# PSUM hand-back waits in the projection and mixer-output matmul loops, and zeroing of the delta state folded into constant loading

A Trainium2 kernel in raw Bass, reviewed for correctness before it was run.

## The reference

~~~python
import math
import jax, jax.numpy as jnp
from jax import lax
import numpy as np
D_MODEL = 1024
BATCH = 1
SEQ = 1024
DEPTH = 1
DEC_BATCH = 8
DEC_SEQ = 8
PAST_LEN = 4096
PAGE_SIZE = 128
ATT_HEADS = 8
N_KV_HEADS = 2
HEAD_DIM = 64
ATT_WIDTH = ATT_HEADS * HEAD_DIM
ROPE_THETA = 500000.0
IDX_HEADS = 8
IDX_DIM = 64
TOPK_MAX = 256
Q_BLOCK = 128
GDN_HEADS = 4
GDN_DK = 128
GDN_DV = 128
GDN_WIDTH = GDN_HEADS * GDN_DV
GDN_CONV_DIM = 2 * GDN_HEADS * GDN_DK + GDN_WIDTH
CONV_K = 4
GDN_CHUNK = 64
MIX_WIDTH = ATT_WIDTH + GDN_WIDTH
D_FF = 2816
LN_EPS = 1e-5
NORM_EPS = 1e-6
DEEP_ALPHA = (2 * DEPTH) ** 0.25
DEEP_BETA = (8 * DEPTH) ** -0.25
SPLITS = (ATT_WIDTH, N_KV_HEADS * HEAD_DIM, N_KV_HEADS * HEAD_DIM, IDX_HEADS * IDX_DIM, IDX_DIM, IDX_HEADS,
          GDN_CONV_DIM, GDN_WIDTH, GDN_HEADS, GDN_HEADS)
IN_WIDTH = sum(SPLITS)
SPLIT_POINTS = tuple(int(s) for s in np.cumsum(SPLITS)[:-1])
kernel_name = 'dsa_gdn_macaron_deepnorm_step'
def layer_norm(x, g, b):
    xf = x.astype(jnp.float32)
    mu = jnp.mean(xf, -1, keepdims=True)
    var = jnp.mean(jnp.square(xf - mu), -1, keepdims=True)
    return ((xf - mu) * lax.rsqrt(var + LN_EPS) * g.astype(jnp.float32) + b.astype(jnp.float32)).astype(x.dtype)
def swiglu(x, w_gate, w_up, w_down):
    return (jax.nn.silu(x @ w_gate) * (x @ w_up)) @ w_down
def ffn_half_step(x, w_gate, w_up, w_down, g, b):
    return layer_norm(DEEP_ALPHA * x + 0.5 * swiglu(x, w_gate, w_up, w_down), g, b)
def mixer_residual(x, att, gdn, w_o, g, b):
    return layer_norm(DEEP_ALPHA * x + jnp.concatenate([att, gdn], -1) @ w_o, g, b)
def rope_partial(x, pos):
    d_rot = x.shape[-1] // 4
    half = d_rot // 2
    inv_freq = ROPE_THETA ** (-jnp.arange(half, dtype=jnp.float32) / half)
    ang = pos.astype(jnp.float32)[:, None] * inv_freq[None, :]
    cos = jnp.cos(ang)[None, :, None, :]
    sin = jnp.sin(ang)[None, :, None, :]
    xr = x[..., :d_rot].astype(jnp.float32)
    x1, x2 = xr[..., :half], xr[..., half:]
    rot = jnp.concatenate([x1 * cos - x2 * sin, x2 * cos + x1 * sin], -1).astype(x.dtype)
    return jnp.concatenate([rot, x[..., d_rot:]], -1)
def mix_projection(h, w_in, pos):
    B, T, _ = h.shape
    q, k, v, qi, ki, wi, qkv, z, b_g, a_g = jnp.split(h @ w_in, SPLIT_POINTS, axis=-1)
    q = rope_partial(q.reshape(B, T, ATT_HEADS, HEAD_DIM), pos)
    k = rope_partial(k.reshape(B, T, N_KV_HEADS, HEAD_DIM), pos)
    v = v.reshape(B, T, N_KV_HEADS, HEAD_DIM)
    qi = rope_partial(qi.reshape(B, T, IDX_HEADS, IDX_DIM), pos)
    ki = rope_partial(ki.reshape(B, T, 1, IDX_DIM), pos)[:, :, 0]
    wi = wi * IDX_HEADS ** -0.5
    return q, k, v, qi, ki, wi, qkv, z, b_g, a_g
def indexer_scores(qi, wi, ki):
    s = jnp.einsum('bqhd,bld->bqhl', qi.astype(jnp.float32), ki.astype(jnp.float32)) * IDX_DIM ** -0.5
    return jnp.einsum('bqhl,bqh->bql', jax.nn.relu(s), wi.astype(jnp.float32))
def sparse_attend(q, ks, vs, valid):
    B, Q, H, d = q.shape
    G = H // N_KV_HEADS
    qg = q.reshape(B, Q, N_KV_HEADS, G, d).astype(jnp.float32)
    s = jnp.einsum('bqkgd,bqnkd->bqkgn', qg, ks.astype(jnp.float32)) * d ** -0.5
    p = jax.nn.softmax(jnp.where(valid[:, :, None, None, :], s, -jnp.inf), axis=-1)
    o = jnp.einsum('bqkgn,bqnkd->bqkgd', p, vs.astype(jnp.float32))
    return o.reshape(B, Q, H * d).astype(q.dtype)
def dsa_prompt(q, k, v, qi, ki, wi):
    B, S = q.shape[:2]
    nblk = S // Q_BLOCK
    ksel = min(TOPK_MAX, S // 4)
    key_pos = jnp.arange(S)
    bidx = jnp.arange(B)[:, None, None]
    def blocks(a):
        return jnp.swapaxes(a.reshape((B, nblk, Q_BLOCK) + a.shape[2:]), 0, 1)
    def attend_block(args):
        q_b, qi_b, wi_b, pos_b = args
        score = indexer_scores(qi_b, wi_b, ki)
        score = jnp.where(key_pos[None, None, :] <= pos_b[None, :, None], score, -jnp.inf)
        _, idx = lax.top_k(score, ksel)
        return sparse_attend(q_b, k[bidx, idx], v[bidx, idx], idx <= pos_b[None, :, None])
    out = lax.map(attend_block, (blocks(q), blocks(qi), blocks(wi), key_pos.reshape(nblk, Q_BLOCK)))
    return jnp.swapaxes(out, 0, 1).reshape(B, S, ATT_WIDTH)
def dsa_sample(q, k, v, qi, ki, wi, cache_k, cache_v, cache_kidx, page_table, layer):
    B, T = q.shape[:2]
    page = cache_k.shape[2]
    past = page_table.shape[1] * page
    L = past + T
    ksel = min(TOPK_MAX, L // 4)
    ki_past = cache_kidx[layer, page_table].reshape(B, past, IDX_DIM)
    ki_all = jnp.concatenate([ki_past, ki.astype(ki_past.dtype)], 1)
    pos_q = past + jnp.arange(T)
    score = indexer_scores(qi, wi, ki_all)
    score = jnp.where(jnp.arange(L)[None, None, :] <= pos_q[None, :, None], score, -jnp.inf)
    _, idx = lax.top_k(score, ksel)
    bidx = jnp.arange(B)[:, None, None]
    from_past = (idx < past)[..., None, None]
    pidx = jnp.minimum(idx, past - 1)
    phys = page_table[bidx, pidx // page]
    off = pidx % page
    nidx = jnp.clip(idx - past, 0, T - 1)
    ks = jnp.where(from_past, cache_k[layer, phys, off], k[bidx, nidx].astype(cache_k.dtype))
    vs = jnp.where(from_past, cache_v[layer, phys, off], v[bidx, nidx].astype(cache_v.dtype))
    return sparse_attend(q, ks, vs, idx <= pos_q[None, :, None])
def l2norm(x):
    xf = x.astype(jnp.float32)
    return xf * lax.rsqrt(jnp.sum(jnp.square(xf), -1, keepdims=True) + NORM_EPS)
def gated_delta_chunked(q, k, v, g, beta, s0):
    B, T, H, dk = q.shape
    dv = v.shape[-1]
    C = GDN_CHUNK
    n = -(-T // C)
    pad = n * C - T
    def to_chunks(a):
        a = jnp.pad(a.astype(jnp.float32), [(0, 0), (0, pad)] + [(0, 0)] * (a.ndim - 2))
        return jnp.swapaxes(jnp.moveaxis(a.reshape((B, n, C) + a.shape[2:]), 1, 0), 2, 3)
    qc = to_chunks(q) * dk ** -0.5
    kc, vc, gc, bc = to_chunks(k), to_chunks(v), to_chunks(g), to_chunks(beta)
    gc = jnp.cumsum(gc, -1)
    causal = jnp.tril(jnp.ones((C, C), bool))
    strict = jnp.tril(jnp.ones((C, C), bool), -1)
    decay = jnp.exp(jnp.where(causal, gc[..., :, None] - gc[..., None, :], -jnp.inf))
    kb = kc * bc[..., None]
    m = jnp.where(strict, jnp.einsum('nbhid,nbhjd->nbhij', kb, kc) * decay, 0.0)
    rhs = jnp.concatenate([vc * bc[..., None], kb * jnp.exp(gc)[..., None]], -1)
    sol = lax.linalg.triangular_solve(m + jnp.eye(C, dtype=jnp.float32), rhs,
                                      left_side=True, lower=True, unit_diagonal=True)
    u, w = sol[..., :dv], sol[..., dv:]
    qk = jnp.where(causal, jnp.einsum('nbhid,nbhjd->nbhij', qc, kc) * decay, 0.0)
    def step(S, xs):
        q_i, k_i, u_i, w_i, g_i, qk_i = xs
        v_new = u_i - jnp.einsum('bhck,bhkv->bhcv', w_i, S)
        o_i = (jnp.einsum('bhck,bhkv->bhcv', q_i * jnp.exp(g_i)[..., None], S)
               + jnp.einsum('bhij,bhjv->bhiv', qk_i, v_new))
        g_last = g_i[..., -1]
        S = (S * jnp.exp(g_last)[..., None, None]
             + jnp.einsum('bhck,bhcv->bhkv', k_i * jnp.exp(g_last[..., None] - g_i)[..., None], v_new))
        return S, o_i
    S, o = lax.scan(step, s0.astype(jnp.float32), (qc, kc, u, w, gc, qk))
    o = jnp.moveaxis(jnp.swapaxes(o, 2, 3), 0, 1).reshape(B, n * C, H, dv)[:, :T]
    return o, S
def gdn_branch(qkv, z, b_g, a_g, conv_buf, s0, conv_w, a_log, dt_bias, norm_w):
    B, T, _ = qkv.shape
    xin = jnp.concatenate([conv_buf.astype(qkv.dtype), qkv], 1)
    y = lax.conv_general_dilated(xin, conv_w[:, None, :].astype(qkv.dtype), window_strides=(1,), padding='VALID',
                                 dimension_numbers=('NWC', 'WIO', 'NWC'), feature_group_count=GDN_CONV_DIM)
    y = jax.nn.silu(y)
    nq = GDN_HEADS * GDN_DK
    q = l2norm(y[..., :nq].reshape(B, T, GDN_HEADS, GDN_DK))
    k = l2norm(y[..., nq:2 * nq].reshape(B, T, GDN_HEADS, GDN_DK))
    v = y[..., 2 * nq:].reshape(B, T, GDN_HEADS, GDN_DV)
    beta = jax.nn.sigmoid(b_g.astype(jnp.float32))
    g = -jnp.exp(a_log.astype(jnp.float32)) * jax.nn.softplus(a_g.astype(jnp.float32) + dt_bias.astype(jnp.float32))
    o, s = gated_delta_chunked(q, k, v, g, beta, s0)
    o = o * lax.rsqrt(jnp.mean(jnp.square(o), -1, keepdims=True) + NORM_EPS) * norm_w.astype(jnp.float32)
    o = o * jax.nn.silu(z.reshape(B, T, GDN_HEADS, GDN_DV).astype(jnp.float32))
    return o.reshape(B, T, GDN_WIDTH).astype(qkv.dtype), s.astype(s0.dtype), xin[:, T:]
def setup_inputs(seed: int = 0) -> dict:
    key = jax.random.key(seed)
    ks = jax.random.split(key, 32)
    f32 = jnp.float32
    n_pages = PAST_LEN // PAGE_SIZE
    n_pool = (DEC_BATCH * n_pages * 5) // 4
    def nrm(k, shape, scale):
        return jax.random.normal(k, shape, f32) * scale
    def gain(k, n):
        return 1.0 + 0.02 * jax.random.normal(k, (DEPTH, n), f32)
    def bias(k, n):
        return 0.02 * jax.random.normal(k, (DEPTH, n), f32)
    dt = jnp.exp(jax.random.uniform(ks[14], (DEPTH, GDN_HEADS), f32, math.log(1e-3), math.log(1e-1)))
    page_table = jax.random.permutation(ks[7], n_pool)[:DEC_BATCH * n_pages].reshape(DEC_BATCH, n_pages).astype(jnp.int32)
    return {
        'x_prompt': nrm(ks[0], (BATCH, SEQ, D_MODEL), 1.0),
        'x_sample': nrm(ks[1], (DEC_BATCH, DEC_SEQ, D_MODEL), 1.0),
        'cache_k': nrm(ks[2], (DEPTH, n_pool, PAGE_SIZE, N_KV_HEADS, HEAD_DIM), 1.0),
        'cache_v': nrm(ks[3], (DEPTH, n_pool, PAGE_SIZE, N_KV_HEADS, HEAD_DIM), 1.0),
        'cache_kidx': nrm(ks[4], (DEPTH, n_pool, PAGE_SIZE, IDX_DIM), 1.0),
        'state_gdn': nrm(ks[5], (DEPTH, DEC_BATCH, GDN_HEADS, GDN_DK, GDN_DV), 0.1),
        'state_conv': nrm(ks[6], (DEPTH, DEC_BATCH, CONV_K - 1, GDN_CONV_DIM), 1.0),
        'page_table': page_table,
        'ffn1_w_gate': nrm(ks[8], (DEPTH, D_MODEL, D_FF), D_MODEL ** -0.5),
        'ffn1_w_up': nrm(ks[9], (DEPTH, D_MODEL, D_FF), D_MODEL ** -0.5),
        'ffn1_w_down': nrm(ks[10], (DEPTH, D_FF, D_MODEL), DEEP_BETA * D_FF ** -0.5),
        'ln1_g': gain(ks[11], D_MODEL),
        'ln1_b': bias(ks[12], D_MODEL),
        'w_in': nrm(ks[13], (DEPTH, D_MODEL, IN_WIDTH), D_MODEL ** -0.5),
        'conv_w': nrm(ks[15], (DEPTH, CONV_K, GDN_CONV_DIM), CONV_K ** -0.5),
        'a_log': jnp.log(jax.random.uniform(ks[16], (DEPTH, GDN_HEADS), f32, 1.0, 16.0)),
        'dt_bias': dt + jnp.log(-jnp.expm1(-dt)),
        'gdn_norm_w': gain(ks[17], GDN_DV),
        'w_o': nrm(ks[18], (DEPTH, MIX_WIDTH, D_MODEL), DEEP_BETA * MIX_WIDTH ** -0.5),
        'ln2_g': gain(ks[19], D_MODEL),
        'ln2_b': bias(ks[20], D_MODEL),
        'ffn2_w_gate': nrm(ks[21], (DEPTH, D_MODEL, D_FF), D_MODEL ** -0.5),
        'ffn2_w_up': nrm(ks[22], (DEPTH, D_MODEL, D_FF), D_MODEL ** -0.5),
        'ffn2_w_down': nrm(ks[23], (DEPTH, D_FF, D_MODEL), DEEP_BETA * D_FF ** -0.5),
        'ln3_g': gain(ks[24], D_MODEL),
        'ln3_b': bias(ks[25], D_MODEL),
    }
def reference(x_prompt, x_sample, cache_k, cache_v, cache_kidx, state_gdn, state_conv, page_table,
              ffn1_w_gate, ffn1_w_up, ffn1_w_down, ln1_g, ln1_b, w_in, conv_w, a_log, dt_bias, gdn_norm_w,
              w_o, ln2_g, ln2_b, ffn2_w_gate, ffn2_w_up, ffn2_w_down, ln3_g, ln3_b):
    B, S, _ = x_prompt.shape
    T = x_sample.shape[1]
    past = page_table.shape[1] * cache_k.shape[2]
    pos_p = jnp.arange(S)
    pos_s = past + jnp.arange(T)
    xp, xs = x_prompt, x_sample
    kp_l, vp_l, ip_l, sp_l, cp_l = [], [], [], [], []
    ks_l, vs_l, is_l, ss_l, cs_l = [], [], [], [], []
    for l in range(DEPTH):
        xp = ffn_half_step(xp, ffn1_w_gate[l], ffn1_w_up[l], ffn1_w_down[l], ln1_g[l], ln1_b[l])
        xs = ffn_half_step(xs, ffn1_w_gate[l], ffn1_w_up[l], ffn1_w_down[l], ln1_g[l], ln1_b[l])
        q, k, v, qi, ki, wi, qkv, z, b_g, a_g = mix_projection(xp, w_in[l], pos_p)
        att = dsa_prompt(q, k, v, qi, ki, wi)
        gdn, s_new, c_new = gdn_branch(qkv, z, b_g, a_g, jnp.zeros((B, CONV_K - 1, GDN_CONV_DIM), xp.dtype),
                                       jnp.zeros((B, GDN_HEADS, GDN_DK, GDN_DV), jnp.float32),
                                       conv_w[l], a_log[l], dt_bias[l], gdn_norm_w[l])
        xp = mixer_residual(xp, att, gdn, w_o[l], ln2_g[l], ln2_b[l])
        kp_l.append(k); vp_l.append(v); ip_l.append(ki); sp_l.append(s_new); cp_l.append(c_new)
        q, k, v, qi, ki, wi, qkv, z, b_g, a_g = mix_projection(xs, w_in[l], pos_s)
        att = dsa_sample(q, k, v, qi, ki, wi, cache_k, cache_v, cache_kidx, page_table, l)
        gdn, s_new, c_new = gdn_branch(qkv, z, b_g, a_g, state_conv[l], state_gdn[l],
                                       conv_w[l], a_log[l], dt_bias[l], gdn_norm_w[l])
        xs = mixer_residual(xs, att, gdn, w_o[l], ln2_g[l], ln2_b[l])
        ks_l.append(k); vs_l.append(v); is_l.append(ki); ss_l.append(s_new); cs_l.append(c_new)
        xp = ffn_half_step(xp, ffn2_w_gate[l], ffn2_w_up[l], ffn2_w_down[l], ln3_g[l], ln3_b[l])
        xs = ffn_half_step(xs, ffn2_w_gate[l], ffn2_w_up[l], ffn2_w_down[l], ln3_g[l], ln3_b[l])
    return (xp, xs,
            jnp.stack(kp_l), jnp.stack(vp_l), jnp.stack(ip_l), jnp.stack(sp_l), jnp.stack(cp_l),
            jnp.stack(ks_l), jnp.stack(vs_l), jnp.stack(is_l), jnp.stack(ss_l), jnp.stack(cs_l))
_drawn_inputs = setup_inputs
def setup_inputs(seed=0):
    import zlib
    import numpy as np
    out = dict(_drawn_inputs(seed))
    spreads = {}
    factors = {'gdn_norm_w': 66.427,
     'ln2_g': 2.806,
     'ln2_b': 2.911,
     'ln3_g': 23.42,
     'ln3_b': 22.96,
     'cache_k': 3.589,
     'cache_v': 2.828,
     'cache_kidx': 2.955}
    for name, (base, spread) in spreads.items():
        noise = np.random.default_rng([zlib.crc32(name.encode()), seed]).standard_normal(out[name].shape)
        drawn = base * np.exp(spread * noise) if base else spread * noise
        out[name] = __import__('jax').numpy.asarray(drawn.astype(out[name].dtype))
    for name, factor in factors.items():
        out[name] = (out[name] * factor).astype(out[name].dtype)
    return out
~~~

## The kernel before

This version passed the check below.

Parts that the change does not touch are left out, as marked.

~~~python
from contextlib import ExitStack
import numpy as np
import concourse.bass as bass
from concourse import mybir
F32 = mybir.dt.float32
F32R = mybir.dt.float32r
BF16 = mybir.dt.bfloat16
I32 = mybir.dt.int32
ALU = mybir.AluOpType
ACT = mybir.ActivationFunctionType
AX = mybir.AxisListType
P = 128
D = 1024
KT = D // P
PROMPT = 1024
DEC_B, DEC_T = 8, 8
SAMPLE = DEC_B * DEC_T
NT = PROMPT + SAMPLE
SLICES = 3
SL = 364
TP = SLICES * SL
TILES = 9
D_FF = 2816
FB = D_FF // P
CHUNKS = FB // 2
ALPHA = 2.0 ** 0.25
LN_EPS = 1e-5
NORM_EPS = 1e-6
# ... lines 29 to 32 left out
class Scope:
    def __init__(self, nc, ctx, name):
        self.nc, self.ctx, self.name = nc, ctx, name
    def sb(self, name, shape, dt=F32):
        return self.ctx.enter_context(self.nc.sbuf_tensor(f"{self.name}_{name}", shape, dt))
    def ps(self, name, shape, dt=F32):
        return self.ctx.enter_context(self.nc.psum_tensor(f"{self.name}_{name}", shape, dt))
    def sem(self, name):
        return self.nc.alloc_semaphore(f"{self.name}_{name}")
# ... lines 42 to 102 left out
def ffn(nc, name, w_gate, w_up, w_down, res, x_hi, x_lo):
    with ExitStack() as ctx:
# ... lines 105 to 202 left out
        def _(act):
# ... lines 204 to 208 left out
            def down_hi(d, first=False):
                for k in range(2):
                    act.wait_ge(raw_in["d"], (d * 2 + k + 1) * 16)
                    if not first:
                        act.wait_ge(down_filled, d * 8)
                    act.activation(d_hi[:, k, :], raw["d"][:, :], ACT.Copy).then_inc(whi_done["d"], 1)
            def gates(g, par, first, last):
                for fb in range(2):
                    n = g * 2 + fb
                    act.wait_ge(gate_filled, n + 1)
                    if not first:
                        act.wait_ge(hlo_done, n - 1)
                    act.activation(act_buf[:, fb, :].rearrange("p (s c) -> p s c", s=SLICES), ps_a[:, :, 0:SL],
                                   ACT.Silu).then_inc(silu_done, 1)
                    if not (last and fb == 1):
                        weight_hi("g", n + 1)
                    act.wait_ge(mul_done, n + 1)
                    if not first:
                        act.wait_ge(down_filled, g * 8 - 8)
                    act.activation(h_hi[:, par, fb, :], act_buf[:, fb, :], ACT.Copy).then_inc(hhi_done, 1)
                    if not (last and fb == 1):
                        weight_hi("u", n + 1)
            weight_hi("g", 0, first=True)
            weight_hi("u", 0, first=True)
            down_hi(0, first=True)
            per_chunk(act, gates, lambda d, last: None if last else down_hi(d + 1))
        @block.vector
        def _(dve):
            def weight_lo(kind, n):
# ... lines 238 to 245 left out
            def gates(g, par, first, last):
                for fb in range(2):
                    n = g * 2 + fb
                    if not (last and fb == 1):
                        weight_lo("g", n + 1)
                    dve.wait_ge(silu_done, n + 1)
# ... lines 252 to 255 left out
                    dve.tensor_tensor(h_lo[:, par, fb, :], act_buf[:, fb, :], h_hi[:, par, fb, :].bitcast(F32),
                                      ALU.subtract).then_inc(hlo_done, 1)
                    if not (last and fb == 1):
                        weight_lo("u", n + 1)
            def down(d, last):
                dve.wait_ge(down_added, d * 8)
                for m in range(8):
                    dve.wait_ge(down_filled, d * 8 + m + 1)
                    r = res[:, m, :].rearrange("p (s c) -> p s c", s=SLICES)
                    dve.scalar_tensor_tensor(r, (ps_a if m % 2 == 0 else ps_b)[:, :, 0:SL], 0.5, r,
                                             ALU.mult, ALU.add).then_inc(down_added, 1)
                if not last:
                    down_lo(d + 1)
            weight_lo("g", 0)
# ... lines 270 to 275 left out
def norm(nc, name, g, b, ones_mean, res, x_hi, x_lo, resid_out=None):
    with ExitStack() as ctx:
# ... lines 278 to 283 left out
        s = Named(sc)
        block = ctx.enter_context(nc.Block())
        cols = slices(SLICES)
        @block.sync
        def _(sp):
            column_load(sp, gb[:, 0, :], g[0], s["gb_in"])
            column_load(sp, gb[:, 1, :], b[0], s["gb_in"])
            if resid_out is not None:
                for i in range(SLICES):
                    sp.wait_ge(s["res_done"], i + 1)
# ... lines 294 to 313 left out
        def _(act):
# ... lines 315 to 322 left out
            def scale(i):
# ... lines 324 to 327 left out
                last.then_inc(s["scaled_act"], 1)
                if x_hi is not None:
                    act.wait_ge(s["scaled_act"], i + 1)
                    act.wait_ge(s["scaled_dve"], i + 1)
# ... lines 332 to 341 left out
            for i in range(1, SLICES):
# ... lines 343 to 345 left out
                scale(i)
                if x_hi is not None:
                    residual(i - 1)
            if x_hi is not None:
                residual(SLICES - 1)
        @block.vector
        def _(dve):
            def centre(i):
# ... lines 354 to 384 left out
            for i in range(1, SLICES):
# ... lines 386 to 388 left out
                normalise(i)
                if x_hi is not None:
                    low(i - 1)
            if x_hi is not None:
                low(SLICES - 1)
def store_tokens(nc, ident, res, y_prompt, y_sample):
    with ExitStack() as ctx:
# ... lines 396 to 399 left out
        out_free = [sc.sem("out_even"), sc.sem("out_odd")]
        block = ctx.enter_context(nc.Block())
        @block.tensor
        def _(pe):
            for t in range(TILES):
# ... lines 405 to 409 left out
                last.then_inc(turned_done, 1)
        @block.vector
        def _(dve):
            for t in range(TILES):
# ... lines 414 to 428 left out
HD = 64
ATT_H = 8
GH = 4
CONV_K = 4
QKV_BLOCKS = 12
W_Q, W_K, W_V, W_QI, W_KI, W_WI, W_QKV, W_Z, W_BA = 0, 512, 640, 768, 1280, 1344, 1352, 2888, 3400
ROT = HD // 4
# ... lines 436 to 444 left out
def rope_tables():
    half = ROT // 2
    inv = (np.float32(500000.0) ** (-np.arange(half, dtype=np.float32) / np.float32(half))).astype(np.float32)
    pos = np.concatenate([np.arange(PROMPT), np.tile(4096 + np.arange(DEC_T), DEC_B)]).astype(np.float32)
# ... lines 449 to 454 left out
ROPE_SWAP = list(range(8, 16)) + list(range(8)) + list(range(16, 32))
def conv_taps(nc, conv_w, state_conv, ident, taps, samp):
    with ExitStack() as ctx:
# ... lines 458 to 462 left out
        rows_in, turned_done = sc.sem("rows_in"), sc.sem("turned_done")
        block = ctx.enter_context(nc.Block())
        @block.sync
        def _(sp):
# ... lines 467 to 469 left out
        def _(pe):
# ... lines 471 to 474 left out
            last.then_inc(turned_done, 1)
        @block.vector
        def _(dve):
            dve.wait_ge(turned_done, 1)
# ... lines 479 to 481 left out
def project(nc, w_in, cos_in, sin_in, x_hi, x_lo, taps, samp, k_t, v_t, ki_t, wba_t, qkv_t, conv_tail,
            q_out, qi_out, z_out):
    plan = projection_plan()
    n_blocks = len(plan)
    assert n_blocks % 2 == 0
    with ExitStack() as ctx:
        sc = Scope(nc, ctx, "proj")
# ... lines 489 to 498 left out
        stored = [sc.sem("stored0"), sc.sem("stored1")]
        tables_in, whi_done, wlo_done, filled, evacuated, vector_step, silu_done = (sc.sem(n) for n in (
            "tables_in", "whi_done", "wlo_done", "filled", "evacuated", "vector_step", "silu_done"))
        block = ctx.enter_context(nc.Block())
        arrived, total, vector_steps, steps = [], [0, 0], [], 0
        for n, (kind, _, parts) in enumerate(plan):
            total[n % 2] += 16 * len(parts)
            arrived.append(total[n % 2])
            steps += {"q": 4, "qi": 4, "k": 4, "ki": 4, "qkv": 5}.get(kind, 0)
            vector_steps.append(steps)
        staged = [n for n, (kind, _, _) in enumerate(plan) if kind in ("q", "qi", "z")]
        @block.sync
        def _(sp):
            sp.dma_start(cos[:, :], cos_in).then_inc(tables_in, 16)
            sp.dma_start(sin[:, :], sin_in).then_inc(tables_in, 16)
            for n, (_, _, parts) in enumerate(plan):
                if n >= 2:
                    sp.wait_ge(wlo_done, n - 1)
                for row, col, width in parts:
                    dst = raw[:, n % 2, :].rearrange("p (k f) -> p k f", k=KT)[:, :, row:row + width]
                    src = w_in[0, :, col:col + width].rearrange("(k p) f -> p k f", p=P)
                    sp.dma_start(dst, src).then_inc(raw_in[n % 2], 16)
        @block.gpsimd
        def _(pool):
            for i, n in enumerate(staged):
                kind, j, _ = plan[n]
                if kind == "z":
                    pool.wait_ge(evacuated, n + 1)
                else:
                    pool.wait_ge(vector_step, vector_steps[n])
                out = {"q": q_out, "qi": qi_out, "z": z_out}[kind]
                pool.dma_start(out[j], stage[:, i % 2, 0:NT]).then_inc(stored[i % 2], 16)
            pool.wait_ge(stored[0], 16 * ((len(staged) + 1) // 2))
            pool.wait_ge(stored[1], 16 * (len(staged) // 2))
        @block.tensor
        def _(pe):
            with pe.Fori(0, n_blocks // 2) as i:
                for par in range(2):
                    pe.wait_ge(wlo_done, i * 2 + par + 1)
                    pe.wait_ge(evacuated, i * 2)
                    three_pass(pe, ps[par], lambda k: w_hi[:, par, k * P:(k + 1) * P],
                               lambda k: w_lo[:, par, k * P:(k + 1) * P], lambda k: x_hi[:, k],
                               lambda k: x_lo[:, k], range(KT)).then_inc(filled, 1)
        def whole(buf):
            return buf.rearrange("p (s c) -> p s c", s=SLICES)
        @block.scalar
        def _(act):
            def weight_hi(n):
                act.wait_ge(raw_in[n % 2], arrived[n])
                if n >= 2:
                    act.wait_ge(filled, n - 1)
                if plan[n][0] == "wba":
                    v = lambda b: b[:, n % 2, :].rearrange("p (k f) -> p k f", k=KT)[:, :, 0:16]
                    act.activation(v(w_hi), v(raw), ACT.Copy).then_inc(whi_done, 1)
                else:
                    act.activation(w_hi[:, n % 2, :], raw[:, n % 2, :], ACT.Copy).then_inc(whi_done, 1)
            weight_hi(0)
            weight_hi(1)
            for n, (kind, j, _) in enumerate(plan):
                src = ps[n % 2][:, :, 0:SL]
                act.wait_ge(filled, n + 1)
                if n >= 2 and vector_steps[n - 2]:
                    act.wait_ge(vector_step, vector_steps[n - 2])
                if kind == "wba":
                    act.activation(whole(wba_t[:, :]), ps[n % 2][0:16, :, 0:SL], ACT.Copy).then_inc(evacuated, 1)
                elif kind == "v":
                    act.activation(whole(v_t[:, :]), src, ACT.Copy).then_inc(evacuated, 1)
                elif kind == "z":
                    i = staged.index(n)
                    act.wait_ge(stored[i % 2], 16 * (i // 2))
                    act.activation(whole(stage[:, i % 2, :]), src, ACT.Silu).then_inc(evacuated, 1)
                elif kind == "qkv":
                    act.activation(samp[:, j, :, 3:11],
                                   ps[n % 2][:, 2, PROMPT - 2 * SL:NT - 2 * SL].rearrange("p (b t) -> p b t", b=DEC_B),
                                   ACT.Copy)
                    act.activation(whole(copied[:, n % 2, :]), src, ACT.Copy).then_inc(evacuated, 1)
                else:
                    act.activation(whole(copied[:, n % 2, :]), src, ACT.Copy).then_inc(evacuated, 1)
                if n + 2 < n_blocks:
                    weight_hi(n + 2)
                if kind == "qkv":
                    act.wait_ge(vector_step, vector_steps[n])
                    act.activation(qkv_t[:, j, 0:PROMPT], qkv_t[:, j, 0:PROMPT], ACT.Silu).then_inc(silu_done, 1)
        @block.vector
        def _(dve):
            count = [0]
# ... lines 585 to 600 left out
            for n, (kind, j, _) in enumerate(plan):
                if n + 2 < n_blocks:
                    weight_lo(n + 2)
                if kind in ("v", "wba", "z"):
                    continue
                dve.wait_ge(evacuated, n + 1)
                c = copied[:, n % 2, 0:NT]
                if kind == "qkv":
# ... lines 609 to 627 left out
def projection_tail(nc, ident, ones, k_t, v_t, ki_t, wba_t, qkv_t, conv_tail, samp, taps, a_log, dt_bias,
                    v_tok, wi_tok, beta, gate, unit, k_out, v_out, ki_out, conv_out, qkv_out):
    with ExitStack() as ctx:
# ... lines 631 to 647 left out
        consts_in, turned_done, tok_done, wba_done, squared, summed, vs, act_step, stored, saved_done, rows_done, \
            conv_ready, sums_ready, roots, gate_in, saved_turned = (
                sc.sem(n) for n in ("consts_in", "turned_done", "tok_done", "wba_done", "squared", "summed",
                                    "vector_step", "act_step", "stored", "saved_done", "rows_done", "conv_ready",
                                    "sums_ready", "roots", "gate_in", "saved_turned"))
        block = ctx.enter_context(nc.Block())
        kinds = [(k_t, P, k_tok), (v_t, P, v_tok), (ki_t, HD, ki_tok)]
        @block.sync
# ... lines 656 to 701 left out
        def _(act):
# ... lines 703 to 731 left out
            act.activation(g2[:, :, :], g2[:, :, :], ACT.Ln, bias=1.0).then_inc(act_step, 1)
        @block.vector
        def _(dve):
            count = [0]
# ... lines 736 to 785 left out
BIG = 1e30
LEVELS = 7
# ... lines 788 to 798 left out
def over_cols(v, n):
    return v.unsqueeze(2).to_broadcast([v.shape[0], v.shape[1], n])
def delta_prompt(nc, ident, ones, masks, qkv_in, beta, gate, unit, state, o_out, top):
    n_chunks = PROMPT // P
    per_chunk_bits = TOP_BITS // n_chunks
    search = {"gates": [(0, "start"), (0, 5)],
# ... lines 805 to 812 left out
              "outputs": [(2, "end"), (3, "start"), (3, 5)],
              "state": [(3, 4), (3, 3)],
              "last": [(3, 2), (3, 1), (3, 0), (3, "end")]}
    search_act = {0: [(0, 0)], 1: [(0, 1), (0, 2)], 2: [(1, 0), (1, 1)], 3: [(1, 2)], 4: [], 5: [(2, 0), (2, 1)],
                  6: [(2, 2)], 7: [(3, 0), (3, 1), (3, 2)]}
    upper, strict, causal_t, levels = masks
    with ExitStack() as ctx:
# ... lines 820 to 838 left out
        s = {n: sc.sem(n) for n in names}
        block = ctx.enter_context(nc.Block())
        @block.sync
        def _(sp):
            with sp.Fori(0, n_chunks) as c:
                sp.wait_ge(s["turned"], c)
                sp.dma_start(cur[:, :, :], qkv_in[:, :, bass.ts(c, P)]).then_inc(s["staged"], 16)
        @block.gpsimd
        def _(pool):
            with pool.Fori(0, n_chunks) as c:
                pool.wait_ge(s["m_done"], c + 1)
                pool.wait_ge(s["u_done1"], c * 6)
# ... lines 851 to 858 left out
        def _(pe):
            with pe.Fori(0, n_chunks) as c:
                pe.wait_ge(s["staged"], c * 16 + 16)
                pe.wait_ge(s["t_copied0"], c * 6)
# ... lines 863 to 1315 left out
TOPK = 256
PAST = 4096
PAGES = 32
N_POOL = 320
KEYS = PAST + DEC_T
LOWEST = -3e38
TOP_TILES = list(range(2, TILES - 1))
WIDTHS = [(t + 1) * P for t in TOP_TILES]
STARTS = [sum(WIDTHS[:i]) for i in range(len(WIDTHS))]
# ... lines 1325 to 1517 left out
ACT_PARTS = 3
TOP_BITS = 32
# ... lines 1520 to 1783 left out
def attend_sample(nc, ident, cache_k, cache_v, q_in, k_t, v_tok, sel_bf, pages, bias_s, mix_hi, mix_lo):
# ... lines 1785 to 1787 left out
    with ExitStack() as ctx:
# ... lines 1789 to 1808 left out
        s = Named(sc)
        block = ctx.enter_context(nc.Block())
        def new_keys(p, b2):
            return slice(PROMPT + (2 * p + b2) * DEC_T, PROMPT + (2 * p + b2 + 1) * DEC_T)
        share = {"A": {"sp": [(0, 0), (0, 1), (0, 2), (0, 3)], "pool": [(1, 0), (1, 1), (1, 2)], "act": [(1, 3)]},
                 "B": {"sp": [(0, 0), (0, 1), (0, 2), (0, 3)], "pool": [(1, 0), (1, 1), (1, 2)], "act": [(1, 3)]}}
        def load_chunk(eng, who, kind, p, i, par, first=False):
            cache, raw, used = (cache_k, k_raw, "turned1") if kind == "A" else (cache_v, v_raw, "v_used")
            if not first:
                eng.wait_ge(s[used], p * chunks + i * bufs + par - bufs + 1)
            for b2, g in share[kind][who]:
                load_page(eng, cache, pages, (p * 2 + b2) * PAGES + (i * bufs + par) * 4 + g,
                          raw[:, par, b2, g, :], s[f"{kind}_in_{who}{par}"])
        def load_all(eng, who):
            for kind, p in order:
                if p == 0:
                    for par in range(bufs):
                        load_chunk(eng, who, kind, p, 0, par, first=True)
                with eng.Fori(1 if p == 0 else 0, chunks // bufs) as i:
                    for par in range(bufs):
                        load_chunk(eng, who, kind, p, i, par)
# ... lines 1830 to 1841 left out
        def _(pe):
            pe.wait_ge(s["tables_made"], 1)
            def part_a(p):
                with pe.Fori(0, chunks // bufs) as i:
                    for par in range(bufs):
                        n = p * chunks + i * bufs + par
# ... lines 1848 to 1869 left out
            def part_b(p):
# ... lines 1871 to 1879 left out
                def chunk(i, par, stop):
# ... lines 1881 to 1893 left out
                    last.then_inc(s["v_used"], 1)
                with pe.Fori(0, chunks // bufs - 1) as i:
                    for par in range(bufs):
                        chunk(i, par, False)
# ... lines 1898 to 1909 left out
        def _(act):
            def part_a(p):
                if p >= 2:
                    act.wait_ge(s["exps_done"], (p - 1) * chunks)
                def chunk(i, par):
# ... lines 1915 to 1919 left out
                    act.activation(scores[:, p % 2, bass.ts(i * bufs + par, 512)], dots[:, par % 2, :], ACT.Copy
                                   ).then_inc(s["dots_read"], 1)
                with act.Fori(0, chunks // bufs - 1) as i:
                    for par in range(bufs):
                        chunk(i, par)
# ... lines 1925 to 1929 left out
            def part_b(p):
# ... lines 1931 to 1942 left out
                def chunk(i, par, first=False):
                    n = p * chunks + i * bufs + par
                    if not first:
                        act.wait_ge(s["probs_turned"], n - 1)
                        act.wait_ge(s["sums_added"], n - 1)
# ... lines 1948 to 1950 left out
                for par in range(bufs):
                    chunk(0, par, first=p == 0 and par < 2)
                with act.Fori(1, chunks // bufs) as i:
                    for par in range(bufs):
                        chunk(i, par)
# ... lines 1956 to 1967 left out
            for kind, p in order:
                (part_a if kind == "A" else part_b)(p)
        @block.vector
        def _(dve):
            own = own_chain(dve, s, "own")
# ... lines 1973 to 1981 left out
            def part_a(p):
                if p >= 2:
                    dve.wait_ge(s["low_made"], p - 1)
                with dve.Fori(0, chunks // bufs) as i:
                    for par in range(bufs):
                        n = p * chunks + i * bufs + par
# ... lines 1988 to 2004 left out
            def part_b(p):
# ... lines 2006 to 2010 left out
                dve.wait_ge(s["sums_moved"], p + 1)
                with dve.Fori(0, chunks // bufs) as i:
                    for par in range(bufs):
                        n = p * chunks + i * bufs + par
# ... lines 2015 to 2035 left out
                    rows = slice(e * HD, (e + 1) * HD)
                    ins = dve.tensor_tensor(mix_view(mix_lo, rows, p), out_view(rows, e),
                                            mix_view(mix_hi, rows, p).bitcast(F32), ALU.subtract)
                ins.then_inc(s["lo_done"], 1)
            for kind, p in order:
                (part_a if kind == "A" else part_b)(p)
def mixer_output(nc, w_o, res_in, mix_hi, mix_lo, res):
    with ExitStack() as ctx:
        sc = Scope(nc, ctx, "wo")
        raw = sc.sb("raw", [P, 2, 1024])
        w_hi = sc.sb("w_hi", [P, 2, 1024], F32R)
        w_lo = sc.sb("w_lo", [P, 2, 1024], F32R)
        ps = [sc.ps("ps_a", [P, SLICES, 512]), sc.ps("ps_b", [P, SLICES, 512])]
        s = Named(sc)
        block = ctx.enter_context(nc.Block())
        @block.sync
        def _(sp):
            for m in range(KT):
                if m >= 2:
                    sp.wait_ge(s["lo_made"], m - 1)
                sp.dma_start(raw[:, m % 2, :].rearrange("p (k f) -> p k f", k=KT),
                             w_o[0, :, m * P:(m + 1) * P].rearrange("(k p) f -> p k f", p=P)
                             ).then_inc(s[f"raw_in{m % 2}"], 16)
        @block.gpsimd
        def _(pool):
            for m in range(KT):
                pool.dma_start(res[:, m, :], res_in[m]).then_inc(s["res_in"], 16)
        @block.tensor
        def _(pe):
            pe.wait_ge(s["mix_padded"], 1)
            with pe.Fori(0, KT // 2) as i:
                for par in range(2):
                    pe.wait_ge(s["lo_made"], i * 2 + par + 1)
                    pe.wait_ge(s["added"], i * 2)
                    three_pass(pe, ps[par], lambda k: w_hi[:, par, k * P:(k + 1) * P],
                               lambda k: w_lo[:, par, k * P:(k + 1) * P], lambda k: mix_hi[:, k],
                               lambda k: mix_lo[:, k], range(KT)).then_inc(s["filled"], 1)
        @block.scalar
        def _(act):
            for m in range(KT):
                act.wait_ge(s[f"raw_in{m % 2}"], 16 * (m // 2 + 1))
                if m >= 2:
                    act.wait_ge(s["filled"], m - 1)
                act.activation(w_hi[:, m % 2, :], raw[:, m % 2, :], ACT.Copy).then_inc(s["hi_made"], 1)
        @block.vector
        def _(dve):
            for mix in (mix_hi, mix_lo):
                ins = dve.memset(mix[:, 0:4, NT:TP].bitcast(F32), 0.0)
            ins.then_inc(s["mix_padded"], 1)
            def low(m):
                dve.wait_ge(s["hi_made"], m + 1)
                dve.tensor_tensor(w_lo[:, m % 2, :], raw[:, m % 2, :], w_hi[:, m % 2, :].bitcast(F32),
                                  ALU.subtract).then_inc(s["lo_made"], 1)
            low(0)
            low(1)
            dve.wait_ge(s["res_in"], 16 * KT)
            for m in range(KT):
                dve.wait_ge(s["filled"], m + 1)
                r = res[:, m, :].rearrange("p (s c) -> p s c", s=SLICES)
                dve.tensor_tensor(r, r, ps[m % 2][:, :, 0:SL], ALU.add).then_inc(s["added"], 1)
                if m + 2 < KT:
                    low(m + 2)
def shape_tables():
    i = np.arange(P)
    later = i[None, :] > i[:, None]
    t = {"ident": np.eye(P, dtype=np.float32), "ones": np.ones((P, P), np.float32),
         "ones_mean": np.full((P, P), 1.0 / D, np.float32)}
    t["cos"], t["sin"] = rope_tables()
    upper, strict, causal_t, levels = delta_masks(P, P)
    t["delta_tables"] = np.stack([upper, strict, causal_t] + levels, 1)
    upper, strict, causal_t, levels = delta_masks(SAMPLE, DEC_T)
    j = np.arange(SAMPLE)
    same = (j[:, None] // DEC_T == j[None, :] // DEC_T).astype(np.float32)
    t["delta_tables_s"] = np.stack([upper, strict, causal_t] + levels + [same], 1)
    t["member"] = (j[:, None] // DEC_T == np.arange(DEC_B)[None, :]).astype(np.float32)
    t["later_low"] = np.where(later, LOWEST, 0.0).astype(np.float32)
    t["later_big"] = np.where(later, -BIG, 0.0).astype(np.float32)
    t["sel"], t["sel_t"], t["head_of"], t["later_new"] = sample_tables()
    t["top_table"], t["top_bits"] = top_tables()
    return t
def load_constants(nc, name, pairs, casts=()):
    with ExitStack() as ctx:
        sc = Scope(nc, ctx, name)
        s = Named(sc)
        block = ctx.enter_context(nc.Block())
        @block.sync
        def _(sp):
            for dst, src in pairs:
                sp.dma_start(dst, src).then_inc(s["in"], 16)
            sp.wait_ge(s["in"], 16 * len(pairs))
        @block.vector
        def _(dve):
            dve.wait_ge(s["in"], 16 * len(pairs))
            for dst, src in casts:
                dve.tensor_copy(dst, src)
def zero(nc, buf):
    with nc.Block() as block:
        @block.vector
        def _(dve):
            dve.memset(buf[:, :, :], 0.0)
def store(nc, dst, src):
    with ExitStack() as ctx:
        stored = Scope(nc, ctx, "state").sem("stored")
        block = ctx.enter_context(nc.Block())
        @block.sync
        def _(sp):
            sp.dma_start(dst, src).then_inc(stored, 16)
            sp.wait_ge(stored, 16)
def decoder_step(nc, a, t, out):
    def dram(name, shape):
        return nc.dram_tensor(name, shape, F32).ap()
    q_d, qi_d, z_d = (dram(n, [4, P, NT]) for n in ("scratch_q", "scratch_qi", "scratch_z"))
    res_d = dram("scratch_res", [KT, P, TP])
    qkv_d = dram("scratch_qkv", [P, QKV_BLOCKS, NT])
    o_d = dram("scratch_o", [TILES, P, GH * P])
    with ExitStack() as ctx:
        sc = Scope(nc, ctx, "main")
        ident, ones, ones_mean = (sc.sb(n, [P, P]) for n in ("ident", "ones", "ones_mean"))
        k_t, ki_t = sc.sb("k_t", [P, TP]), sc.sb("ki_t", [P, TP])
        v_tok = sc.sb("v_tok", [P, TILES, P])
        wi_tok = sc.sb("wi_tok", [P, TILES, 8])
        beta, gate = sc.sb("beta", [P, TILES, GH]), sc.sb("gate", [P, TILES, GH])
        unit = sc.sb("unit", [P, TILES, 8])
        with nc.cleanup_on_exit():
            load_constants(nc, "tables", [(ident[:, :], t["ident"]), (ones[:, :], t["ones"]),
                                          (ones_mean[:, :], t["ones_mean"])])
        with ExitStack() as c1:
            m = Scope(nc, c1, "first")
            x_hi = m.sb("x_hi", [P, KT, TP], F32R)
            x_lo = m.sb("x_lo", [P, KT, TP], F32R)
            with ExitStack() as c2:
                res = Scope(nc, c2, "first").sb("res", [P, KT, TP])
                with nc.cleanup_on_exit():
                    load_tokens(nc, a["x_prompt"], a["x_sample"], ident, res, x_hi, x_lo)
                with nc.cleanup_on_exit():
                    ffn(nc, "ffn1", a["ffn1_w_gate"], a["ffn1_w_up"], a["ffn1_w_down"], res, x_hi, x_lo)
                with nc.cleanup_on_exit():
                    norm(nc, "ln1", a["ln1_g"], a["ln1_b"], ones_mean, res, x_hi, x_lo, resid_out=res_d)
            qkv_t = m.sb("qkv_t", [P, QKV_BLOCKS, NT])
            v_t, wba_t = m.sb("v_t", [P, TP]), m.sb("wba_t", [16, TP])
            taps, samp = m.sb("taps", [P, QKV_BLOCKS, CONV_K]), m.sb("samp", [P, QKV_BLOCKS, DEC_B, 11])
            conv_tail = m.sb("conv_tail", [P, QKV_BLOCKS, 3])
            with nc.cleanup_on_exit():
                conv_taps(nc, a["conv_w"], a["state_conv"], ident, taps, samp)
            with nc.cleanup_on_exit():
                project(nc, a["w_in"], t["cos"], t["sin"], x_hi, x_lo, taps, samp, k_t, v_t, ki_t, wba_t,
                        qkv_t, conv_tail, q_d, qi_d, z_d)
            with nc.cleanup_on_exit():
                projection_tail(
                    nc, ident, ones, k_t, v_t, ki_t, wba_t, qkv_t, conv_tail, samp, taps, a["a_log"],
# ... lines 2186 to 2194 left out
        with ExitStack() as c1:
# ... lines 2196 to 2198 left out
            with ExitStack() as c2:
                g = Scope(nc, c2, "gdn_s")
                tab_s = g.sb("tab_s", [SAMPLE, 7, SAMPLE])
                member = g.sb("member", [SAMPLE, DEC_B])
                with nc.cleanup_on_exit():
                    load_constants(nc, "sample_tables", [(tab_s[:, :, :], t["delta_tables_s"]),
                                                         (member[:, :], t["member"])])
                with nc.cleanup_on_exit():
                    delta_sample(nc, ident, ones, (tab_s[:, 0], tab_s[:, 1], tab_s[:, 2],
                                                   [tab_s[:, 3 + l] for l in range(3)]), tab_s[:, 6],
# ... lines 2209 to 2211 left out
            with ExitStack() as c2:
# ... lines 2213 to 2217 left out
                with ExitStack() as c3:
                    i = Scope(nc, c3, "index")
                    scores_p, scores_s = i.sb("scores_p", [P, sum(WIDTHS)]), i.sb("scores_s", [SAMPLE, KEYS])
                    top_table, top_bits = i.sb("top_table", [P, 4, 7]), i.sb("top_bits", [P, TOP_BITS + 7], I32)
                    with ExitStack() as c4:
                        j = Scope(nc, c4, "qi")
                        qi = j.sb("qi", [P, 4, NT])
                        later_low, later_big = j.sb("later_low", [P, P]), j.sb("later_big", [P, P])
                        sel, sel_t = j.sb("sel", [SAMPLE, 4, P]), j.sb("sel_t", [P, 4, SAMPLE])
                        head_of, later_new = j.sb("head_of", [P, 8]), j.sb("later_new", [SAMPLE, DEC_T])
                        with nc.cleanup_on_exit():
                            load_constants(nc, "index_tables", [
                                (later_low[:, :], t["later_low"]), (later_big[:, :], t["later_big"]),
                                (sel[:, :, :], t["sel"]), (sel_t[:, :, :], t["sel_t"]), (head_of[:, :], t["head_of"]),
                                (later_new[:, :], t["later_new"]), (top_table[:, :, :], t["top_table"]),
                                (top_bits[:, :], t["top_bits"]),
                                (pages[:, :], a["page_table"].rearrange("b p -> (b p)").unsqueeze(0))],
                                [(ident_bf[:, :], ident[:, :]), (later_bf[:, :], later_big[:, :]),
                                 (sel_bf[:, :, :], sel[:, :, :])])
                        with nc.cleanup_on_exit():
                            index_prompt(nc, qi_d, ki_t, wi_tok, later_low[:, :], qi, scores_p)
                        with nc.cleanup_on_exit():
                            index_sample(nc, ident[:, :], a["cache_kidx"], qi, ki_t, wi_tok, sel[:, :, :],
                                         sel_t[:, :, :], head_of[:, :], later_new[:, :], pages, scores_s)
                    top = TopSearch(nc, c3, top_table[:, :, :], top_bits[:, :], scores_p, scores_s, bias_p, bias_s)
                    with nc.cleanup_on_exit():
                        top_begin(nc, top)
                    with ExitStack() as c4:
                        g = Scope(nc, c4, "gdn")
                        state = g.sb("state", [P, GH, P])
                        tab = g.sb("tab", [P, 10, P])
                        with nc.cleanup_on_exit():
                            load_constants(nc, "delta_tables", [(tab[:, :, :], t["delta_tables"])])
                        with nc.cleanup_on_exit():
                            zero(nc, state)
                        with nc.cleanup_on_exit():
                            delta_prompt(nc, ident, ones, (tab[:, 0], tab[:, 1], tab[:, 2],
                                                           [tab[:, 3 + l] for l in range(7)]),
                                         qkv_d, beta, gate, unit, state, o_d, top)
                        with nc.cleanup_on_exit():
                            store(nc, out["gdn_prompt"].rearrange("l b h k v -> k (l b h) v"), state[:, :, :])
                    with nc.cleanup_on_exit():
                        delta_finish(nc, ident, a["gdn_norm_w"], z_d, o_d, mix_hi, mix_lo)
                    with nc.cleanup_on_exit():
                        attend_prompt(nc, ident[:, :], ident_bf[:, :], later_bf[:, :], q_d, k_t, v_tok, top,
                                      mix_hi, mix_lo)
                with nc.cleanup_on_exit():
                    attend_sample(nc, ident[:, :], a["cache_k"].rearrange("l n p k d -> l n p (k d)"),
                                  a["cache_v"].rearrange("l n p k d -> l n p (k d)"), q_d, k_t, v_tok, sel_bf, pages,
                                  bias_s, mix_hi, mix_lo)
            with ExitStack() as c2:
                res = Scope(nc, c2, "second").sb("res", [P, KT, TP])
                with nc.cleanup_on_exit():
                    mixer_output(nc, a["w_o"], res_d, mix_hi, mix_lo, res)
                with nc.cleanup_on_exit():
                    norm(nc, "ln2", a["ln2_g"], a["ln2_b"], ones_mean, res, mix_hi, mix_lo)
                with nc.cleanup_on_exit():
                    ffn(nc, "ffn2", a["ffn2_w_gate"], a["ffn2_w_up"], a["ffn2_w_down"], res, mix_hi, mix_lo)
                with nc.cleanup_on_exit():
                    norm(nc, "ln3", a["ln3_g"], a["ln3_b"], ones_mean, res, None, None)
                with nc.cleanup_on_exit():
                    store_tokens(nc, ident, res, out["y_prompt"], out["y_sample"])
_INS = ["x_prompt", "x_sample", "cache_k", "cache_v", "cache_kidx", "state_gdn", "state_conv", "page_table",
        "ffn1_w_gate", "ffn1_w_up", "ffn1_w_down", "ln1_g", "ln1_b", "w_in", "conv_w", "a_log", "dt_bias",
        "gdn_norm_w", "w_o", "ln2_g", "ln2_b", "ffn2_w_gate", "ffn2_w_up", "ffn2_w_down", "ln3_g", "ln3_b"]
_OUTS = {"y_prompt": (1, 1024, 1024), "y_sample": (8, 8, 1024), "k_prompt": (1, 1, 1024, 2, 64),
# ... lines 2284 to 2286 left out
def kernel(**inputs):
# ... lines 2288 to 2293 left out
    for name, v in {**arrays, **tables}.items():
        aps[name] = nc.dram_tensor(name, v.shape, mybir.dt.from_np(v.dtype), kind="ExternalInput").ap()
    out = {n: nc.dram_tensor(f"out_{n}", shape, F32, kind="ExternalOutput").ap() for n, shape in _OUTS.items()}
# ... lines 2297 to 2300 left out
~~~

## The change

The two matmul loops alternate between two PSUM groups. The change makes TensorE wait only for the group it is about to overwrite, so it can fill one group while the other is still being evacuated. The first pair of blocks is peeled off with no hand-back wait, and the loop then starts at 1. Separately, the delta state is zeroed inside the block that loads the delta tables, which saves one block and its cleanup.

~~~diff
--- before.py
+++ after.py
@@ -531,15 +531,19 @@
             pool.wait_ge(stored[0], 16 * ((len(staged) + 1) // 2))
             pool.wait_ge(stored[1], 16 * (len(staged) // 2))
         @block.tensor
         def _(pe):
-            with pe.Fori(0, n_blocks // 2) as i:
+            def pair(i, first=False):
                 for par in range(2):
                     pe.wait_ge(wlo_done, i * 2 + par + 1)
-                    pe.wait_ge(evacuated, i * 2)
+                    if not first:
+                        pe.wait_ge(evacuated, i * 2 + par - 1)
                     three_pass(pe, ps[par], lambda k: w_hi[:, par, k * P:(k + 1) * P],
                                lambda k: w_lo[:, par, k * P:(k + 1) * P], lambda k: x_hi[:, k],
                                lambda k: x_lo[:, k], range(KT)).then_inc(filled, 1)
+            pair(0, first=True)
+            with pe.Fori(1, n_blocks // 2) as i:
+                pair(i)
         def whole(buf):
             return buf.rearrange("p (s c) -> p s c", s=SLICES)
         @block.scalar
         def _(act):
@@ -2062,15 +2066,19 @@
                 pool.dma_start(res[:, m, :], res_in[m]).then_inc(s["res_in"], 16)
         @block.tensor
         def _(pe):
             pe.wait_ge(s["mix_padded"], 1)
-            with pe.Fori(0, KT // 2) as i:
+            def pair(i, first=False):
                 for par in range(2):
                     pe.wait_ge(s["lo_made"], i * 2 + par + 1)
-                    pe.wait_ge(s["added"], i * 2)
+                    if not first:
+                        pe.wait_ge(s["added"], i * 2 + par - 1)
                     three_pass(pe, ps[par], lambda k: w_hi[:, par, k * P:(k + 1) * P],
                                lambda k: w_lo[:, par, k * P:(k + 1) * P], lambda k: mix_hi[:, k],
                                lambda k: mix_lo[:, k], range(KT)).then_inc(s["filled"], 1)
+            pair(0, first=True)
+            with pe.Fori(1, KT // 2) as i:
+                pair(i)
         @block.scalar
         def _(act):
             for m in range(KT):
                 act.wait_ge(s[f"raw_in{m % 2}"], 16 * (m // 2 + 1))
@@ -2112,9 +2120,9 @@
     t["later_big"] = np.where(later, -BIG, 0.0).astype(np.float32)
     t["sel"], t["sel_t"], t["head_of"], t["later_new"] = sample_tables()
     t["top_table"], t["top_bits"] = top_tables()
     return t
-def load_constants(nc, name, pairs, casts=()):
+def load_constants(nc, name, pairs, casts=(), zeros=()):
     with ExitStack() as ctx:
         sc = Scope(nc, ctx, name)
         s = Named(sc)
         block = ctx.enter_context(nc.Block())
@@ -2124,16 +2132,13 @@
                 sp.dma_start(dst, src).then_inc(s["in"], 16)
             sp.wait_ge(s["in"], 16 * len(pairs))
         @block.vector
         def _(dve):
+            for buf in zeros:
+                dve.memset(buf[:, :, :], 0.0)
             dve.wait_ge(s["in"], 16 * len(pairs))
             for dst, src in casts:
                 dve.tensor_copy(dst, src)
-def zero(nc, buf):
-    with nc.Block() as block:
-        @block.vector
-        def _(dve):
-            dve.memset(buf[:, :, :], 0.0)
 def store(nc, dst, src):
     with ExitStack() as ctx:
         stored = Scope(nc, ctx, "state").sem("stored")
         block = ctx.enter_context(nc.Block())
@@ -2246,11 +2251,9 @@
                         g = Scope(nc, c4, "gdn")
                         state = g.sb("state", [P, GH, P])
                         tab = g.sb("tab", [P, 10, P])
                         with nc.cleanup_on_exit():
-                            load_constants(nc, "delta_tables", [(tab[:, :, :], t["delta_tables"])])
-                        with nc.cleanup_on_exit():
-                            zero(nc, state)
+                            load_constants(nc, "delta_tables", [(tab[:, :, :], t["delta_tables"])], zeros=(state,))
                         with nc.cleanup_on_exit():
                             delta_prompt(nc, ident, ones, (tab[:, 0], tab[:, 1], tab[:, 2],
                                                            [tab[:, 3 + l] for l in range(7)]),
                                          qkv_d, beta, gate, unit, state, o_d, top)
~~~

## The check

The check is the build for the chip, then a run in the instruction-level simulator with its race detector on. The run must end, and the outputs must be finite and agree with the reference within bounds. The ways it can end:

A. it passes
B. a data race: two accesses to the same memory (SBUF, PSUM or DRAM) that nothing orders, a PSUM bank conflict among them
C. a semaphore race: a wait that different increments can meet, or an increment or clear that is not ordered with a wait and can change what the wait sees
D. deadlock or hang: instructions wait on each other for ever, whether the build finds the cycle, the simulator stops, or the run times out
E. NaN or inf turns up in an output or on the way
F. wrong values: finite, but they differ from the reference by more than the check allows
G. a read of memory that was never written or still holds another tile's data, or an access out of bounds
H. the build refuses the kernel: no space, an operand or instruction that the hardware rules do not allow, or a check of the builder such as low-precision accumulation
I. the chip stops the program with an error

## The review, before the run

**`project`, PSUM groups.** TensorE writes `ps[par]` for block n = 2i + par, and ScalarE reads it. The previous tenant of that group is block n − 2. ScalarE adds one to `evacuated` per block in block order, so block n − 2 is read out once the count is n − 1.
- The new wait is `i * 2 + par - 1`, which is n − 1 for both parities. At i = 1 it asks for 1 (block 0) and 2 (block 1). At i = 13 it asks for 25 and 26.
- The old wait was 2i for both, so parity 0 is looser by one and parity 1 is unchanged. Blocks 0 and 1 have no previous tenant, so skipping their waits is right.

**The two-read case.** A `qkv` block reads the group twice: into `samp` with no increment, then into `copied` with the increment. Parity 1's `evacuated` wait already counted only that second increment, and the twelve consecutive `qkv` blocks cover both parities. Parity 0 now uses an arrangement that passed before.

**VectorE as a hidden reader.** The visible code reads `copied[:, n % 2, 0:NT]` after `evacuated`. Had the omitted `qkv` lines read PSUM, the unchanged odd-block wait would already have been too weak.

**Bank conflict.** Each group is three 2 KiB banks, indexed as `[:, :, 0:SL]` with a 512-float pitch in the mixer. Filling one group while the other is read already happened at parity 1, and the new overlap is its mirror image.

**Weights.** `weight_hi(n)` waits `filled >= n - 1`, so `w_hi[:, n % 2]` is rewritten only after block n − 2 has finished. TensorE still waits `wlo_done >= n + 1`. The body of `weight_lo` is not shown, but it needs `w_hi` first, and nothing in its ordering used the removed strictness. `raw` is guarded by `wlo_done`, untouched.

**`mixer_output`.** VectorE reads `ps[m % 2]` and increments `added`, so block m − 2 is finished at count m − 1, again `i * 2 + par - 1`. VectorE also issues `low(m)` after the add for block m − 2, so the `lo_made` wait already points the same way. `mix_padded` is still awaited before the peeled pair. Four pairs run: one peeled and `Fori(1, 4)`.

**Semaphores and progress.** Each changed wait watches a semaphore raised by one in-order engine, so no other increment can meet it. Every threshold is lower than or equal to the old one, so no new cycle can form. The numbers of pairs stay 14 and 4, the peeled one included, and totals of `filled` stay 28 and 8.

**Builder.** `pair(0, first=True)` uses plain integers. The loop expression has the same form as `par - bufs + 1` in `load_chunk`, and `Fori` from 1 is used in `attend_sample`. The smallest value is 1, never negative. The lambdas over `par` are used as before.

**State zeroing.** `state` and `tab` are separate live allocations, so the memset and the table DMA do not overlap in memory. Old users of those bytes, such as `qi`, ended in earlier blocks. The table DMA already started at this point without a further wait, and `mixer_output` opens with an unguarded VectorE memset in the same way. The removed `zero` also had no completion semaphore and relied on the block exit, as do the casts in `load_constants`. `delta_prompt` still begins after that exit. Shape and dtype of the memset are unchanged.

**Numerics.** The order of accumulation inside `three_pass` is the same for every block.

**Least trust.** `zero` is deleted while parts of the file are not shown. A second caller would be a build error. The only visible caller is the replaced one, and the omitted stretches of `decoder_step` look like argument lists and allocations. Next comes the parity-0 hand-back in `project`, closed by the arithmetic above.

Chances: A 94%, B 2%, C 0.5%, D 0.5%, E 0.3%, F 0.7%, G 0.5%, H 1.3%, I 0.2%.

Forecast: A

## The result

The version passed the check.

## Which parts matter

Each of these was run through the same check:

- the change without its part at lines 2066 to 2073 (from `with pe.Fori(0, KT // 2) as i:`) of the kernel before: passed the check
- the change without its part at lines 2128 to 2128 (from `dve.wait_ge(s["in"], 16 * len(pairs))`) of the kernel before: read memory that it had not written, or went out of bounds ("RuntimeError: Attempt to read data for sbuf tensor gdn_state (id: 135) accessed memory that's potentially conflicting with /   - qi_qi (line 37, ")

## Why

The change has two independent parts: looser PSUM hand-back waits in two loops, and a moved memset. The full version passed.

**PSUM groups in `project`.** ScalarE evacuates blocks in order and adds one to `evacuated` per block. Block n = 2i + par overwrites the group last used by block n − 2, which is read out at count n − 1. The new line `pe.wait_ge(evacuated, i * 2 + par - 1)` asks for exactly that.
- At i = 1 it asks for 1 and 2.
- For parity 1 the value is 2i, the same as before. Only parity 0 loosens, by one.

The two blocks of `pair(0, first=True)` have no earlier tenant in this function, so they need no hand-back wait. With `pe.Fori(1, n_blocks // 2)` the number of pairs is unchanged, and so is the final count of `filled`.

**The block read twice.** A `qkv` block is read first into `samp`, with no increment, then into `copied` with `.then_inc(evacuated, 1)`. Both reads are ScalarE instructions in program order, so the increment on the second covers the first. Parity 1's `evacuated` wait already had this value in the version before, which passed; parity 0's now has it too.

**PSUM groups in `mixer_output`.** Here VectorE reads `ps[m % 2]` and increments `added`, and the same arithmetic holds. A second line gives the same order: VectorE issues `low(m + 2)` only after the add of block m. Hence `pe.wait_ge(s["lo_made"], i * 2 + par + 1)` for block n ≥ 2 already implies that the add of block n − 2 came first. The run with this part reverted also passed, as expected, because the old wait is nowhere looser, it passed in the version before, and the parts are independent.

**Small slips in the waits (not run).**
- With `par - 2`, block 2 would ask for 0. In `project`, the `evacuated` wait would then no longer protect block 0's group.
- With `par + 1`, TensorE would wait, before filling block n, for the evacuation of block n. In ScalarE's code `act.wait_ge(filled, n + 1)` stands before that evacuation and `filled` rises only after TensorE's wait, so the two would wait on each other.

**Zeroing of `state`.** The memset now stands in `load_constants`, ahead of `dve.wait_ge(s["in"], 16 * len(pairs))`. It writes only `state`, while the DMA in that block writes `tab`, a separate live allocation. `delta_prompt` starts after that block ends. The removed `zero` also relied on its block's exit. Other callers keep `zeros=()` and are unaffected.

The second partial run shows that this memset is essential. With `zero` gone and the loop over `zeros` left out, the read of `gdn_state` was refused as "potentially conflicting with" `qi_qi`. So at least some of the bytes of `state` had belonged to `qi`, whose scope closed earlier, and nothing else had made them valid before that read. The same message confirms that the memset lands on reused memory. What makes that safe is that `index_prompt` and `index_sample`, the visible users of `qi`, ended in earlier blocks, with `top_begin` between.

**Not settled.** No run isolates the `project` part with a weaker or stronger wait. The body of `weight_lo` in `project` is left out, so whether `wlo_done` alone would also order the PSUM reuse there is not shown. Whether any time was saved is not shown either.

## On a chip

The simulator pass does not show how TensorE writes and ScalarE or VectorE reads overlap in real time. The Trainium skill's page "PSUM — Partial Sum Buffer" states that two engines on one bank and quadrant at once raise an error and spoil data, while different banks are clean; in the code the overlapped groups are the two distinct buffers `ps[0]` and `ps[1]`. No chip run or timing is shown.

## The review in hindsight

The forecast was right. The deciding step was "which is n − 1 for both parities", followed by the remark that parity 1 is unchanged. This reduces the change in the loop's hand-back waits to parity 0 and lets the passing version vouch for the two-read `qkv` case.

On the memset, naming `qi` as an old user of the bytes matched the tool's message in the partial run. The review also noticed that `lo_made` already orders the mixer's reuse.

One real gap is that it asked whether the memset was safe to move, but not what would happen if it did not execute. `zero` was the only visible initialiser of `state`, so `zeros=(state,)` together with the loop over `zeros` is now the sole thing between `delta_prompt` and an invalid read. The second partial run shows that to be a part the pass depends on.

## What to carry to other kernels

When a wait on a two-buffer rotation is loosened, write down which block last used the buffer and the semaphore count at which its last reader has finished, then compare that with the new threshold for each parity. Where one parity already ran with the tight value and passed, the other parity has a tested pattern to match, though a different wait may have been what ordered it. When an initialiser is moved and its old function deleted, check that the new place really executes it before the first read: memory reused from a closed scope is not valid until written, and the partial run here failed on exactly that.
